# A change to a kernel

A Trainium2 kernel in Tile. Each change is traced through the code before it is run; then its result is given, and at the end why.

## The inputs

From the reference program:

~~~python
D_MODEL = 2048
BATCH = 1
SEQ = 256
DEPTH = 2
HEAD_DIM = 128
N_HEADS = D_MODEL // HEAD_DIM
A_Q_HEADS = N_HEADS // 2
A_KV_HEADS = A_Q_HEADS // 4
A_HALF_WINDOW = 128
B_HEADS = N_HEADS - A_Q_HEADS
B_CONFIGS = ((128, 1), (512, 4), (2048, 16))
C_HEADS = N_HEADS
GRID_W = 64
NA_KH = 8
NA_KW = 16
RMS_EPS = 1e-5
NEG = -1e30
A_Q_COLS = A_Q_HEADS * HEAD_DIM
A_KV_COLS = A_KV_HEADS * HEAD_DIM
B_COLS = B_HEADS * HEAD_DIM
AB_WIDTH = A_Q_COLS + B_COLS
AB_SPLITS = (A_Q_COLS,
             A_Q_COLS + A_KV_COLS,
             A_Q_COLS + 2 * A_KV_COLS,
             A_Q_COLS + 2 * A_KV_COLS + B_COLS,
             A_Q_COLS + 2 * A_KV_COLS + 2 * B_COLS,
             A_Q_COLS + 2 * A_KV_COLS + 3 * B_COLS)
AB_IN_COLS = A_Q_COLS + 2 * A_KV_COLS + 3 * B_COLS + AB_WIDTH
C_WIDTH = C_HEADS * HEAD_DIM
C_IN_COLS = 4 * C_WIDTH
DEPTH_2 = 1
POOL_WINDOWS = (2, 4, 8, 16)
POOL_GROUPS = 4
POOL_GROUP_DIM = D_MODEL // 16
GDN_HEAD_DIM = 128
GDN_CONV = 4
def setup_inputs(seed=0):
    out = dict(first_inputs(seed))
    for name, value in second_inputs(seed + 1).items():
        if name != "x":
            out[name + "_2"] = value
    return out
def setup_inputs(seed=0):
    import zlib
    import numpy as np
    out = dict(_drawn_inputs(seed))
    spreads = {}
    factors = {'ln_ab': 7.675,
     'sink_a': 4.877,
     'ln_c': 8.0,
     'rpb_c': 4.262,
     'norm1_w_2': 3.823,
     'pool_b_2': 64.0,
     'gdn_norm_w_2': 23.605,
     'lru_conv_b_2': 10.573,
     'lru_ba_2': 200.0,
     'lru_bx_2': 198.16,
     'norm2_w_2': 12.386,
     'final_norm_w_2': 22.687,
     'pool_scale_2': 7.782}
    for name, (base, spread) in spreads.items():
        noise = np.random.default_rng([zlib.crc32(name.encode()), seed]).standard_normal(out[name].shape)
        drawn = base * np.exp(spread * noise) if base else spread * noise
        out[name] = __import__('jax').numpy.asarray(drawn.astype(out[name].dtype))
    for name, factor in factors.items():
        out[name] = (out[name] * factor).astype(out[name].dtype)
    return out
~~~

## The kernel

This version passes the check below.

~~~python
from collections import deque
from contextlib import ExitStack
import numpy as np
import concourse.bass as bass
from concourse import mybir
F32 = mybir.dt.float32
F32R = mybir.dt.float32r
AF = mybir.ActivationFunctionType
ALU = mybir.AluOpType
AX = mybir.AxisListType.X
D = 2048
T = 256
P = 128
KT = D // P
HD = 128
NEG = -1e30
QK_SCALE = HD ** -0.5
GDN_H = 6
LRU_B = 6
POOL_G = 4
FF = 3 * D
FT = FF // P
PCOL = {}
_n = 0
for _name, _w in (("ln_ab", 16), ("ln_c", 16), ("ln_f", 16), ("norm1", 16), ("norm2", 16), ("fin", 16),
                  ("gconv", 72), ("lconv", 24), ("lconv_b", 6), ("lba", 6), ("lbx", 6), ("llam", 6),
                  ("pb", 4), ("psc", 4), ("fconv", 144), ("gnorm", 1)):
    PCOL[_name] = _n
    _n += _w
NP = _n
RCOL = {"sink": 0, "alog": 8, "dtb": 14}
NR = 20
CCOL = {}
_n = 0
for _name, _w in (("ident", 128), ("incl", 128), ("after", 128), ("m1", 128), ("m2", 128), ("m4", 128),
                  ("m8", 128), ("m16", 128), ("m32", 128), ("ones", 1), ("cmask", 64), ("cnt", 64)):
    CCOL[_name] = _n
    _n += _w
NCONST = _n
LEVELS = (1, 2, 4, 8, 16, 32)
ORDER_2 = [(0, 0), (1, 0), (0, 1), (1, 1), (0, 2), (3, 0), (0, 3), (3, 1), (0, 4), (3, 2), (0, 5), (1, 2), (2, 0),
           (1, 3), (2, 1), (3, 3), (2, 2), (3, 4), (2, 3), (3, 5), (1, 4), (1, 5)]
def tile_kernel(tc, a, out, upto="out"):
    nc = tc.nc
    V, S, G, PE = nc.vector, nc.scalar, nc.gpsimd, nc.tensor
    with ExitStack() as ctx:
        pool = ctx.enter_context(tc.tile_pool(name="sb", bufs=1))
        psum = ctx.enter_context(tc.tile_pool(name="ps", bufs=1, space=bass.MemoryType.PSUM))
        ctx.enter_context(tc.manual_schedule())
        counter = [0]
        NT, ND, NG = 30, 7, 14
        def sb(shape, tag, bufs=1, dtype=F32):
            counter[0] += 1
            return pool.tile(shape, dtype, tag=tag, name=f"{tag}_{counter[0]}", bufs=bufs)
        def tmp(*shape):
            t = sb([P, T], "t", NT)
            if not shape:
                return t
            return t.rearrange("p (a b) -> p a b", a=shape[0])
        phase = ctx.enter_context(ExitStack())
        att_pool = phase.enter_context(tc.tile_pool(name="att", bufs=1))
        late = {}
        def wide():
            counter[0] += 1
            return att_pool.tile([P, 2 * T + 8], F32, tag="d", name=f"d_{counter[0]}", bufs=ND)
        def gtile():
            if not late:
                phase.close()
                late["pool"] = ctx.enter_context(tc.tile_pool(name="late", bufs=1))
            counter[0] += 1
            return late["pool"].tile([P, T], F32, tag="g", name=f"g_{counter[0]}", bufs=NG)
        def ps(tag, bufs):
            counter[0] += 1
            return psum.tile([P, 2 * T], F32, tag=tag, name=f"{tag}_{counter[0]}", bufs=bufs)
        NRAW, NWHL, AHEAD, LOAD = 3, 10, 2, 4
        NQ, KQ = 4, KT // 4
        const = sb([P, NCONST], "const")
        par = sb([P, NP], "par")
        rows = sb([P, NR], "rows")
        neghalf = sb([P, 16], "neghalf")
        V.memset(neghalf, -0.5)
        S.activation(sb([P, 1], "first"), neghalf[:, :1], AF.Copy)
        def cst(name, w=P):
            return const[:, CCOL[name]:CCOL[name] + w]
        ident = cst("ident")
        ones = cst("ones", 1)
        def col(name, i=0):
            c = PCOL[name] + i
            return par[:, c:c + 1]
        def cols_of(name, n):
            return par[:, PCOL[name]:PCOL[name] + n]
        units = []
        hooks = {}
        def unit(w, hl, evac, kind="F", quick=False):
            units.append({"i": len(units), "w": w, "hl": hl, "evac": evac, "kind": kind, "quick": quick,
                          "whl": [None] * NQ})
        def at_load(f, after=0):
            hooks.setdefault(len(units) + after, []).append(f)
        def load_quarter(u, q):
            if q == 0:
                u["raw"] = sb([P, KT, P], "raw", NRAW)
            s = slice(KQ * q, KQ * (q + 1))
            nc.sync.dma_start(u["raw"][:, s, :], u["w"][:, s, :])
        def load_unit(u):
            if u["kind"] == "S":
                raw = sb([P, KT, 12], "raw12")
                nc.sync.dma_start(raw, u["w"])
            else:
                raw = sb([P, KT, P], "raw", NRAW)
                for j in range(2):
                    s = slice(j * KT // 2, (j + 1) * KT // 2)
                    nc.sync.dma_start(raw[:, s, :], u["w"][:, s, :])
            u["raw"] = raw
            for f in hooks.pop(u["i"], []):
                f()
        def split_unit(u, q):
            n = 12 if u["kind"] == "S" else P
            if u["kind"] == "S":
                w = sb([P, KQ, 2, 12], "whl12", NQ, F32R)
            else:
                w = sb([P, KQ, 2, P], "whl", NWHL, F32R)
            r = u["raw"][:, KQ * q:KQ * (q + 1), :]
            S.activation(w[:, :, 0, :], r, AF.Copy)
            V.tensor_sub(w[:, :, 1, :], r, w[:, :, 0, :].bitcast(F32))
            u["whl"][q] = w
        def mm_unit(u, q):
            if q == 0:
                u["acc"] = ps("s" if u["i"] < 2 else "t", 2) if u["i"] < 4 else ps("acc", 3)
            acc, w, hl = u["acc"], u["whl"][q], u["hl"]
            for j in range(KQ):
                k = KQ * q + j
                if u["kind"] == "F":
                    PE.matmul(acc, lhsT=w[:, j, 0, :], rhs=hl[k], start=(k == 0), stop=False)
                    PE.matmul(acc[:, T:], lhsT=w[:, j, 1, :], rhs=hl[k][:, :T], start=False, stop=(k == KT - 1))
                elif u["kind"] == "G":
                    o = acc[:, :T]
                    PE.matmul(o, lhsT=w[:, j, 0, :], rhs=hl[k][:, :T], start=(k == 0), stop=False)
                    PE.matmul(o, lhsT=w[:, j, 0, :], rhs=hl[k][:, T:], start=False, stop=False)
                    PE.matmul(o, lhsT=w[:, j, 1, :], rhs=hl[k][:, :T], start=False, stop=(k == KT - 1))
                else:
                    PE.matmul(acc[:24, :], lhsT=w[:, j, :, :], rhs=hl[k], start=(k == 0), stop=(k == KT - 1))
        tasks = []
        evacs, hold = [], []
        tasks_early = []
        def step(l):
            for g in list(l):
                if next(g, "end") == "end":
                    l.remove(g)
        def queue(pending, width, more):
            live = []
            while True:
                while pending and len(live) < width:
                    live.append(pending.popleft())
                for g in list(live):
                    if next(g, "end") == "end":
                        live.remove(g)
                if not live and not pending and not more():
                    return
                yield
        x4 = [sb([P, KQ, T], f"x{i}") for i in range(NQ)]
        x = [x4[i // KQ][:, i % KQ, :] for i in range(KT)]
        def hl_tile():
            return sb([P, 2 * T], "hl", 34, F32R)
        def make_hl(src, g):
            t = hl_tile()
            S.activation(t[:, :T], src, AF.Copy, scale=g)
            V.scalar_tensor_tensor(t[:, T:], src, g, t[:, :T].bitcast(F32), op0=ALU.mult, op1=ALU.subtract)
            return t
        def sumsq(acc, src, first, scale=1.0):
            if first:
                S.activation(acc, src, AF.Square, scale=scale)
            else:
                sq = tmp()
                S.activation(sq, src, AF.Square, scale=scale)
                V.tensor_add(acc, acc, sq)
        def token_sums(p, at, acc):
            for t in range(2):
                PE.matmul(p[:, at + t:at + t + 1], lhsT=acc[:, t * P:(t + 1) * P], rhs=ones, start=True,
                          stop=True)
        def rsqrt_cols(dst, src, scale, eps):
            V.tensor_scalar(dst, src, scale, eps, op0=ALU.mult, op1=ALU.add)
            G.tensor_tensor(dst, dst, neghalf[:, :dst.shape[-1]], op=ALU.pow)
        def spread(p, at, c):
            for t in range(2):
                PE.transpose(p[:, at + t * P:at + (t + 1) * P], c[:, t:t + 1].to_broadcast([P, P]), ident)
        def row_tile(p, at):
            r = tmp()
            S.activation(r, p[:, at:at + T], AF.Copy)
            return r
        def small(n, bufs=4):
            return sb([P, n], f"c{n}", bufs)
        def norm_task(acc, res, eps):
            yield
            p = ps("aux", 1)
            token_sums(p, 0, acc)
            res["col"] = c = small(2, 8)
            rsqrt_cols(c, p[:, :2], 1.0 / D, eps)
            yield
            yield
            p = ps("aux", 1)
            spread(p, 0, c)
            res["row"] = row_tile(p, 0)
        def product(u):
            b = tmp()
            S.activation(b, u["acc"][:, T:], AF.Copy)
            V.tensor_add(b, b, u["acc"][:, :T])
            return b
        def proj_out(u, rn):
            if u["kind"] == "G":
                b = tmp()
                V.tensor_mul(b, u["acc"][:, :T], rn["row"])
                return b
            b = product(u)
            V.tensor_mul(b, b, rn["row"])
            return b
        def transposed(src):
            p = ps("aux", 1)
            for t in range(2):
                PE.transpose(p[:, t * P:(t + 1) * P], src[:, t * P:(t + 1) * P], ident)
            return row_tile(p, 0).rearrange("p (t d) -> p t d", t=2)
        def silu2(z):
            th = tmp()
            S.activation(th, z, AF.Tanh, scale=0.5)
            V.scalar_tensor_tensor(th, th, 1.0, z, op0=ALU.add, op1=ALU.mult)
            return th
        def residual(u, i):
            if u["kind"] == "F":
                V.tensor_add(x[i], x[i], u["acc"][:, T:])
            V.tensor_add(x[i], x[i], u["acc"][:, :T])
        def conv(src, name, taps, stride, i):
            c = tmp()
            S.activation(c, src, AF.Copy, scale=col(name, (taps - 1) * stride + i))
            for d in range(1, taps):
                V.scalar_tensor_tensor(c[:, d:], src[:, :T - d], col(name, (taps - 1 - d) * stride + i), c[:, d:],
                                       op0=ALU.mult, op1=ALU.add)
                yield
            return c
        class Gated:
            def __init__(self, y, i):
                self.y, self.i = y, i
                self.zs = self.o = None
            def merge(self):
                if self.zs is not None and self.o is not None:
                    V.tensor_mul(self.o, self.o, self.zs)
                    yield
                    self.y[self.i] = make_hl(self.o, 0.5)
            def take_z(self, u, rn):
                z = proj_out(u, rn)
                yield
                self.zs = silu2(z)
                yield
                yield from self.merge()
            def take_o(self, o):
                self.o = o
                yield from self.merge()
        def head(gated, q, k, v, bias, sink=None):
            n = T + 1 if sink is not None else T
            p = ps("s", 2)
            for t in range(2):
                PE.matmul(p[:, t * T:(t + 1) * T], lhsT=q[:, t * P:(t + 1) * P], rhs=k, start=True, stop=True)
            w = wide()
            s = w[:, :2 * T + 2].rearrange("p (t s) -> p t s", t=2)
            V.scalar_tensor_tensor(s[:, :, :T], p.rearrange("p (t s) -> p t s", t=2), QK_SCALE, bias,
                                   op0=ALU.mult, op1=ALU.add)
            if sink is not None:
                for t in range(2):
                    G.tensor_copy(s[:, t, T:], sink)
            m = small(2, 8)
            V.tensor_reduce(m, s[:, :, :n], axis=AX, op=ALU.max, negate=True)
            yield
            l = small(2, 8)
            for t in range(2):
                S.activation(s[:, t, :n], s[:, t, :n], AF.Exp, bias=m[:, t:t + 1], accum_out=l[:, t:t + 1])
            V.reciprocal(l, l)
            for t in range(2):
                V.tensor_scalar(s[:, t, :T], s[:, t, :T], l[:, t:t + 1], None, op0=ALU.mult)
            yield
            yield
            pt = ps("t", 2)
            for j in range(2):
                for t in range(2):
                    PE.transpose(pt[:, j * T + t * P:j * T + (t + 1) * P], s[:, t, j * P:(j + 1) * P], ident)
            w = wide()
            ptt = w[:, :2 * T].rearrange("p (j q) -> p j q", j=2)
            S.activation(ptt, pt.rearrange("p (j q) -> p j q", j=2), AF.Copy)
            yield
            yield
            po = ps("t", 2)
            for j in range(2):
                PE.matmul(po[:, :T], lhsT=v[:, j, :], rhs=ptt[:, j, :], start=(j == 0), stop=(j == 1))
            o = row_tile(po, 0)
            yield
            yield from gated.take_o(o)
        keep = {}
        def ev_keep(key, rn):
            def f(u):
                keep[key] = proj_out(u, rn)
                return
                yield
            return f
        def ev_v(key, rn):
            def f(u):
                v = proj_out(u, rn)
                yield
                yield
                keep[key] = transposed(v)
            return f
        def ev_q(gated, rn, kk, kv, kb, sink=None):
            def f(u):
                q = proj_out(u, rn)
                yield
                yield
                tasks.append(head(gated, q, keep[kk], keep[kv], keep[kb], sink))
            return f
        def ev_z(gated, rn):
            return lambda u: gated.take_z(u, rn)
        rn_ab, rn_c, rn_f, rn_1, rn_2, rn_o = {}, {}, {}, {}, {}, {}
        hl_ab, y_ab, hl_c, y_c, hl_1, mix, hl_2 = ([None] * KT for _ in range(7))
        g_ab = [Gated(y_ab, h) for h in range(16)]
        W = a["w_ab"]
        def ab_bias(h):
            def f():
                w = wide()
                b = w[:, :2 * T].rearrange("p (t s) -> p t s", t=2)
                nc.sync.dma_start(b, a["ab_bias"][h])
                keep["bias", h] = b
            return f
        def ab_q(h):
            at_load(ab_bias(h))
            if h < 8:
                g = h // 4
                sink = rows[:, RCOL["sink"] + h:RCOL["sink"] + h + 1]
                unit(W[h], hl_ab, ev_q(g_ab[h], rn_ab, ("k", g), ("v", g), ("bias", h), sink))
            else:
                unit(W[12 + h - 8], hl_ab, ev_q(g_ab[h], rn_ab, ("k", h), ("v", h), ("bias", h)))
        def ab_z(h):
            unit(W[36 + h], hl_ab, ev_z(g_ab[h], rn_ab), quick=(h == 15))
        for g in range(2):
            unit(W[8 + g], hl_ab, ev_keep(("k", g), rn_ab))
            unit(W[10 + g], hl_ab, ev_v(("v", g), rn_ab))
            for j in range(4):
                ab_q(4 * g + j)
                if g == 1 and j > 0:
                    ab_z(j - 1)
        for h in range(8, 16):
            unit(W[20 + h - 8], hl_ab, ev_keep(("k", h), rn_ab))
            unit(W[28 + h - 8], hl_ab, ev_v(("v", h), rn_ab))
            ab_q(h)
            ab_z(h - 5)
        for h in range(11, 16):
            ab_z(h)
        def stat(name, i, scale=1.0):
            if i == 0:
                keep[name] = tmp()
            sumsq(keep[name], x[i], i == 0, scale)
        def ev_res_c(i):
            def f(u):
                residual(u, i)
                yield
                hl_c[i] = make_hl(x[i], col("ln_c", i))
                yield
                stat("ss", i)
                if i == KT - 1:
                    tasks.append(norm_task(keep["ss"], rn_c, 1e-5))
            return f
        for i in range(KT):
            unit(a["w_oab"][i], y_ab, ev_res_c(i), quick=(i == KT - 1))
        g_c = [Gated(y_c, h) for h in range(16)]
        g01 = sb([P, KT], "g01")
        dram = ctx.enter_context(tc.tile_pool(name="dram", bufs=1, space=bass.MemoryType.DRAM))
        rel = dram.tile([16, 64, 7, 64], F32, name="rel")
        def c_rel(i):
            def f():
                r = a["rpb"]
                nc.sync.dma_start(rel[:, :, i, :], bass.AP(tensor=r.tensor, offset=r.offset + (i + 4) * 31 + 15,
                                                           ap=[[465, 16], [-1, 64], [1, 64]]))
            return f
        for i in range(7):
            hooks.setdefault(20 + 2 * i, []).append(c_rel(i))
        def c_bias(h):
            def f():
                w = wide()
                for row in range(4):
                    t, r2 = row // 2, row % 2
                    nc.sync.dma_start(w[r2 * 64:(r2 + 1) * 64, t * T:(t + 1) * T],
                                      rel[h, :, 3 - row:7 - row, :].rearrange("c i w -> c (i w)"))
                b = w[:, :2 * T].rearrange("p (n w) -> p n w", n=8)
                m = cst("cmask", 64).unsqueeze(1).to_broadcast([P, 8, 64])
                keep["cb", h] = (w, b, m)
            return f
        def ev_kc(h):
            def f(u):
                keep["k", h] = proj_out(u, rn_c)
                yield
                w, b, m = keep["cb", h]
                V.tensor_add(b, b, m)
                keep["bias", h] = w[:, :2 * T].rearrange("p (t s) -> p t s", t=2)
            return f
        def ev_res_1(i):
            def f(u):
                residual(u, i)
                if i == 0:
                    V.tensor_mul(g01, cols_of("ln_f", KT), cols_of("norm1", KT))
                yield
                hl_1[i] = make_hl(x[i], g01[:, i:i + 1])
                yield
                stat("ss", i)
                yield
                stat("ss1", i, col("ln_f", i))
                if i == KT - 1:
                    tasks.append(norm_between())
            return f
        def norm_between():
            yield
            p = ps("aux", 1)
            token_sums(p, 0, keep["ss"])
            token_sums(p, 2, keep["ss1"])
            cf, c1, s1 = small(2, 8), small(2, 8), small(2, 8)
            V.tensor_scalar(s1, p[:, 2:4], 1.0 / D, None, op0=ALU.mult)
            rsqrt_cols(cf, p[:, :2], 1.0 / D, 1e-5)
            V.tensor_mul(s1, s1, cf)
            V.tensor_mul(s1, s1, cf)
            rsqrt_cols(c1, s1, 1.0, 1e-6)
            V.tensor_mul(c1, c1, cf)
            yield
            yield
            p = ps("aux", 1)
            spread(p, 0, c1)
            spread(p, T, cf)
            rn_1["col"], rn_1["row"] = c1, row_tile(p, 0)
            rn_1["res"] = row_tile(p, T)
        W = a["w_c"]
        if upto != "ab":
            lag = 3
            for h in range(16):
                at_load(c_bias(h))
                unit(W[16 + h], hl_c, ev_kc(h))
                unit(W[32 + h], hl_c, ev_v(("v", h), rn_c))
                unit(W[h], hl_c, ev_q(g_c[h], rn_c, ("k", h), ("v", h), ("bias", h)))
                if h >= lag:
                    unit(W[48 + h - lag], hl_c, ev_z(g_c[h - lag], rn_c))
            for h in range(16 - lag, 16):
                unit(W[48 + h], hl_c, ev_z(g_c[h], rn_c), quick=(h == 15))
            for i in range(KT):
                unit(a["w_oc"][i], y_c, ev_res_1(i), quick=(i == KT - 1))
        W = a["w_2"]
        if upto in ("m", "f", "out"):
            def ev_abt(u):
                acc = u["acc"]
                lh = [tmp(), tmp()]
                for i in range(2):
                    S.activation(lh[i][:24, :], acc[:24, i * T:(i + 1) * T], AF.Copy)
                yield
                yield
                p = ps("aux", 1)
                for i in range(2):
                    for t in range(2):
                        PE.transpose(p[:, 48 * i + 24 * t:48 * i + 24 * t + 24], lh[i][:24, t * P:(t + 1) * P],
                                     ident[:24, :24])
                pv = p[:, :96].rearrange("p (i t c) -> p i t c", i=2, t=2)
                ab = small(24, 2).rearrange("p (t c) -> p t c", t=2)
                S.activation(ab, pv[:, 0, :, 12:], AF.Copy)
                V.tensor_add(ab, ab, pv[:, 1, :, :12])
                V.tensor_add(ab, ab, pv[:, 0, :, :12])
                for t in range(2):
                    V.tensor_scalar(ab[:, t, :], ab[:, t, :], rn_1["col"][:, t:t + 1], None, op0=ALU.mult)
                yield
                tasks.append(gdn_small(ab))
            cc = {}
            def softplus(dst, y, shape):
                def t():
                    counter[0] += 1
                    return sb(shape, f"sp{counter[0]}")
                n, e, r, q, h = t(), t(), t(), t(), t()
                V.tensor_scalar(n, y, -1.0, None, op0=ALU.mult)
                V.tensor_tensor(n, n, y, op=ALU.min)
                S.activation(e, n, AF.Exp)
                yield
                V.tensor_scalar(r, e, 2.0, None, op0=ALU.add)
                V.reciprocal(r, r)
                yield
                V.tensor_mul(r, r, e)
                V.tensor_mul(q, r, r)
                V.tensor_scalar(h, q, 1.0 / 15, 1.0 / 13, op0=ALU.mult, op1=ALU.add)
                for d in (11, 9, 7, 5, 3, 1):
                    yield
                    V.tensor_mul(h, h, q)
                    V.tensor_scalar(h, h, 1.0 / d, None, op0=ALU.add)
                yield
                V.tensor_mul(h, h, r)
                V.tensor_scalar(n, y, 0.0, None, op0=ALU.max)
                V.scalar_tensor_tensor(dst, h, 2.0, n, op0=ALU.mult, op1=ALU.add)
            def gdn_small(ab):
                n = 2 * GDN_H
                three = [P, 2, GDN_H]
                for name in ("inc", "g", "beta", "beta_h", "wk", "kd"):
                    cc[name] = sb(three, "gs_" + name)
                dtb = rows[:, RCOL["dtb"]:RCOL["dtb"] + GDN_H].unsqueeze(1).to_broadcast(three)
                alog = rows[:, RCOL["alog"]:RCOL["alog"] + GDN_H]
                V.tensor_add(cc["inc"], ab[:, :, :GDN_H], dtb)
                yield from softplus(cc["inc"], cc["inc"], three)
                yield
                ea = sb([P, GDN_H], "gs_ea")
                S.activation(ea, alog, AF.Exp)
                S.activation(cc["beta"], ab[:, :, GDN_H:], AF.Tanh, scale=0.5)
                V.scalar_tensor_tensor(cc["inc"], cc["inc"], -1.0, ea.unsqueeze(1).to_broadcast(three),
                                       op0=ALU.mult, op1=ALU.mult)
                V.tensor_scalar(cc["beta"], cc["beta"], 0.5, 0.5, op0=ALU.mult, op1=ALU.add)
                V.tensor_scalar(cc["beta_h"], cc["beta"], 0.5, None, op0=ALU.mult)
                yield
                yield
                p = ps("aux", 1)
                PE.matmul(p[:, :n], lhsT=cst("incl"), rhs=cc["inc"].rearrange("p t h -> p (t h)"), start=True, stop=True)
                PE.matmul(p[:, n:2 * n], lhsT=cst("after"), rhs=cc["inc"].rearrange("p t h -> p (t h)"),
                          start=True, stop=True)
                pv = p[:, :2 * n].rearrange("p (k t h) -> p k t h", k=2, t=2)
                S.activation(cc["g"], pv[:, 0], AF.Copy)
                S.activation(cc["wk"], pv[:, 0], AF.Exp)
                S.activation(cc["kd"], pv[:, 1], AF.Exp)
                V.tensor_mul(cc["wk"], cc["wk"], cc["beta"])
            g_g = [Gated(mix, POOL_G + h) for h in range(GDN_H)]
            g_l = [None] * LRU_B
            gdn_wait = deque()
            gdn_left = [GDN_H]
            def ev_gconv(key, which, h):
                def f(u):
                    b = proj_out(u, rn_1)
                    yield
                    c = yield from conv(b, "gconv", 4, 18, which * GDN_H + h)
                    yield
                    keep[key, h] = silu2(c)
                    if which == 2:
                        yield
                        gdn_left[0] -= 1
                        gdn_wait.append(gdn(h))
                        if h == 0:
                            tasks.append(queue(gdn_wait, 2, lambda: gdn_left[0] > 0))
                return f
            def two(tile):
                return tile.rearrange("p (t c) -> p t c", t=2)
            def half(tile, b, which):
                return tile.rearrange("p (n two b) -> p n two b", two=2, b=b)[:, :, which, :]
            def gdn(h):
                tg = "s" if h % 2 == 0 else "t"
                def pt():
                    return ps(tg, 2)
                def hcol(name, t):
                    return cc[name][:, t, h:h + 1]
                kp, qp, vp = keep["gk", h], keep["gq", h], keep["gv", h]
                sk, sq = tmp(), tmp()
                S.activation(sk, kp, AF.Square)
                S.activation(sq, qp, AF.Square)
                yield
                yield
                p = pt()
                token_sums(p, 0, sk)
                token_sums(p, 2, sq)
                r4 = small(4, 6)
                rsqrt_cols(r4, p[:, :4], 1.0, 4e-6)
                q2 = small(2, 8)
                p = pt()
                for t in range(2):
                    PE.transpose(p[:, t * P:(t + 1) * P], vp[:, t * P:(t + 1) * P], ident)
                rv = gtile()
                for t in range(2):
                    S.activation(rv[:, t * P:(t + 1) * P], p[:, t * P:(t + 1) * P], AF.Copy, scale=hcol("beta_h", t))
                yield
                yield
                p = pt()
                spread(p, 0, r4[:, :2])
                for t in range(2):
                    PE.transpose(p[:, T + t * P:T + (t + 1) * P], hcol("g", t).to_broadcast([P, P]), ident)
                kn = gtile()
                V.tensor_mul(kn, kp, p[:, :T])
                e, eg = gtile(), tmp()
                for t in range(2):
                    s = slice(t * P, (t + 1) * P)
                    S.activation(e[:, s], p[:, T + t * P:T + (t + 1) * P], AF.Relu, scale=-1.0, bias=hcol("g", t))
                S.activation(eg, p[:, T:], AF.Exp)
                S.activation(e, e, AF.Exp, scale=-1.0)
                V.tensor_mul(q2, r4[:, 2:4], r4[:, 2:4])
                yield
                egl = small(4, 6)
                V.tensor_copy(egl, eg.rearrange("p (j c) -> p j c", c=64)[:, :, 63])
                V.tensor_mul(two(e), two(e), cst("incl").unsqueeze(1).to_broadcast([P, 2, P]))
                yield
                p = pt()
                for t in range(2):
                    s = slice(t * P, (t + 1) * P)
                    PE.transpose(p[:, s], kn[:, s], ident)
                rk, kd = gtile(), gtile()
                for t in range(2):
                    s = slice(t * P, (t + 1) * P)
                    S.activation(rk[:, s], p[:, s], AF.Copy, scale=hcol("wk", t))
                    S.activation(kd[:, s], p[:, s], AF.Copy, scale=hcol("kd", t))
                qd = gtile()
                V.tensor_mul(qd, qp, eg)
                yield
                p = pt()
                for t in range(2):
                    s = slice(t * P, (t + 1) * P)
                    PE.matmul(p[:, T + t * P:T + (t + 1) * P], lhsT=kn[:, s], rhs=qp[:, s], start=True, stop=True)
                    PE.transpose(p[:, s], hcol("beta", t).to_broadcast([P, P]), ident)
                at = gtile()
                V.tensor_mul(at, p[:, T:], e)
                V.tensor_mul(e, e, p[:, :T])
                yield
                yield
                p = pt()
                for t in range(2):
                    s = slice(t * P, (t + 1) * P)
                    PE.matmul(p[:, s], lhsT=kn[:, s], rhs=kn[:, s], start=True, stop=True)
                V.tensor_mul(e, e, p[:, :T])
                def level(b, o=None):
                    o = tmp() if o is None else o
                    V.tensor_mul(two(o), two(e), cst(f"m{b}").unsqueeze(1).to_broadcast([P, 2, P]))
                    return o
                ti, wi = level(1, gtile()), tmp()
                V.scalar_tensor_tensor(two(ti), two(ti), -1.0, ident.unsqueeze(1).to_broadcast([P, 2, P]),
                                       op0=ALU.mult, op1=ALU.add)
                yield
                yield
                p = pt()
                for t in range(2):
                    s = slice(t * P, (t + 1) * P)
                    PE.transpose(p[:, s], ti[:, s], ident)
                S.activation(wi, p[:, :T], AF.Copy)
                o = level(2)
                yield
                yield
                for b in LEVELS[1:]:
                    p = pt()
                    for t in range(2):
                        s = slice(t * P, (t + 1) * P)
                        PE.matmul(p[:, s], lhsT=o[:, s], rhs=wi[:, s], start=True, stop=True)
                    xx = row_tile(p, 0)
                    if b < 32:
                        o = level(2 * b)
                    yield
                    p = pt()
                    for t in range(2):
                        s = slice(t * P, (t + 1) * P)
                        d = slice(t * 64, (t + 1) * 64)
                        PE.matmul(p[:, d].rearrange("p (n b) -> p n b", b=b), lhsT=xx[:, s],
                                  rhs=half(ti[:, s], b, 1), start=True, stop=True)
                        if b < 32:
                            d = slice(P + t * 64, P + (t + 1) * 64)
                            PE.matmul(p[:, d].rearrange("p (n b) -> p n b", b=b), lhsT=ti[:, s],
                                      rhs=half(xx[:, s], b, 0), start=True, stop=True)
                    if b < 32:
                        v = half(wi, b, 0)
                        V.tensor_sub(v, v, p[:, P:T].rearrange("p (n b) -> p n b", b=b))
                    v = half(ti, b, 1)
                    V.tensor_sub(v, v, p[:, :P].rearrange("p (n b) -> p n b", b=b))
                    yield
                p = pt()
                for t in range(2):
                    s = slice(t * P, (t + 1) * P)
                    PE.matmul(p[:, s], lhsT=rk[:, s], rhs=ti[:, s], start=True, stop=True)
                nw = gtile()
                S.activation(nw, p[:, :T], AF.Copy, scale=-1.0)
                yield
                yield
                st, vn, oo = None, tmp(2), tmp(2)
                for j in range(4):
                    t, r = j // 2, slice(j % 2 * 64, j % 2 * 64 + 64)
                    cs = slice(j * 64, (j + 1) * 64)
                    p = pt()
                    PE.matmul(p[r, :P], lhsT=ti[:, cs], rhs=rv[:, t * P:(t + 1) * P], start=True, stop=(j == 0))
                    if j > 0:
                        PE.matmul(p[r, :P], lhsT=nw[:, cs], rhs=st, start=False, stop=True)
                    S.activation(vn[r, t, :], p[r, :P], AF.Copy)
                    yield
                    if j == 0:
                        yield
                    p = pt()
                    if j > 0:
                        PE.matmul(p[r, :P], lhsT=qd[:, cs], rhs=st, start=True, stop=False)
                    PE.matmul(p[r, :P], lhsT=at[r, cs], rhs=vn[r, t, :], start=(j == 0), stop=True)
                    if j < 3:
                        PE.matmul(p[:, P:T], lhsT=kd[r, t * P:(t + 1) * P], rhs=vn[r, t, :], start=True, stop=True)
                    if j == 0:
                        st = sb([P, P], "gdn_state", 4)
                        S.activation(st, p[:, P:T], AF.Copy)
                    elif j < 3:
                        s2 = sb([P, P], "gdn_state", 4)
                        V.scalar_tensor_tensor(s2, st, egl[:, j:j + 1], p[:, P:T], op0=ALU.mult, op1=ALU.add)
                        st = s2
                    S.activation(oo[r, t, :], p[r, :P], AF.Copy)
                    yield
                ms = small(2, 8)
                sq = tmp(2)
                for t in range(2):
                    S.activation(sq[:, t, :], oo[:, t, :], AF.Square, accum_out=ms[:, t:t + 1])
                yield
                V.tensor_mul(ms, ms, q2)
                rsqrt_cols(ms, ms, 1.0 / (HD * HD), 1e-6)
                yield
                yield
                V.scalar_tensor_tensor(ms, ms, HD ** -0.5, r4[:, 2:4], op0=ALU.mult, op1=ALU.mult)
                yield
                for t in range(2):
                    S.activation(oo[:, t, :], oo[:, t, :], AF.Copy, scale=ms[:, t:t + 1])
                yield
                yield
                yield
                p = pt()
                for t in range(2):
                    PE.transpose(p[:, t * P:(t + 1) * P], oo[:, t, :], ident)
                y = tmp()
                S.activation(y, p[:, :T], AF.Copy, scale=col("gnorm"))
                yield
                yield from g_g[h].take_o(y)
            lru_c = {}
            def lru_small():
                y, sp = sb([P, LRU_B], "ls_y"), sb([P, LRU_B], "ls_sp")
                V.tensor_scalar(y, cols_of("llam", LRU_B), -1.0, None, op0=ALU.mult)
                yield from softplus(sp, y, [P, LRU_B])
                lru_c["m"] = sb([P, LRU_B], "ls_m")
                V.tensor_scalar(lru_c["m"], sp, -2.0, None, op0=ALU.mult)
                lru_c["m2"] = sb([P, LRU_B], "ls_m2")
                V.tensor_scalar(lru_c["m2"], sp, -4.0, None, op0=ALU.mult)
                for n in ("lba", "lbx"):
                    lru_c[n] = sb([P, LRU_B], "ls_" + n)
                    V.tensor_scalar(lru_c[n], cols_of(n, LRU_B), 0.5, None, op0=ALU.mult)
            def lru_load(j):
                def f():
                    w = tmp(2)
                    nc.sync.dma_start(w[:, 0, :], a["lru_wa"][j])
                    nc.sync.dma_start(w[:, 1, :], a["lru_wx"][j])
                    keep["lw", j] = w
                return f
            def ev_xr(j):
                def f(u):
                    b = proj_out(u, rn_1)
                    yield
                    c = yield from conv(b, "lconv", 4, LRU_B, j)
                    V.tensor_scalar(c, c, col("lconv_b", j), None, op0=ALU.add)
                    yield
                    yield
                    yield
                    tasks.append(lru_gates(j, c))
                return f
            def lru_gates(j, xc):
                w = keep["lw", j]
                p = ps("aux", 1)
                for i in range(2):
                    PE.matmul(p[:, i * T:(i + 1) * T], lhsT=w[:, i, :], rhs=xc, start=True, stop=True)
                tr, ti = tmp(), tmp()
                m, m2 = lru_c["m"][:, j:j + 1], lru_c["m2"][:, j:j + 1]
                S.activation(tr, p[:, :T], AF.Tanh, scale=0.5, bias=lru_c["lba"][:, j:j + 1])
                S.activation(ti, p[:, T:], AF.Tanh, scale=0.5, bias=lru_c["lbx"][:, j:j + 1])
                yield
                w = tmp()
                S.activation(w, tr, AF.Exp, scale=m2, bias=m2)
                S.activation(tr, tr, AF.Tanh, scale=m, bias=m)
                V.scalar_tensor_tensor(ti, ti, 1.0, xc, op0=ALU.add, op1=ALU.mult)
                yield
                b = tmp()
                V.scalar_tensor_tensor(b, w, 1.0, ti, op0=ALU.add, op1=ALU.mult)
                V.tensor_scalar(tr, tr, -0.25, 1e-30, op0=ALU.mult, op1=ALU.max)
                yield
                first = small(1, 8)
                V.tensor_scalar(first, ti[:, :1], 0.5, None, op0=ALU.mult)
                keep["lru", j] = (tr, w, b, first)
                if j % 3 == 2:
                    yield
                    for i in range(j - 2, j + 1):
                        S.activation(keep["lru", i][0], keep["lru", i][0], AF.Sqrt)
                    for i in range(j - 2, j + 1):
                        tr, w, b, first = keep["lru", i]
                        V.tensor_mul(b, b, tr)
                        V.tensor_copy(b[:, :1], first)
                        yield
                        hh = tmp()
                        V.tensor_tensor_scan(hh, w, b, initial=0.0, op0=ALU.mult, op1=ALU.add)
                        yield
                        yield from g_l[i].take_o(hh)
            class GatedGelu(Gated):
                def take_z(self, u, rn):
                    g = proj_out(u, rn)
                    yield
                    c = tmp()
                    S.activation(c, g, AF.Square, scale=0.044715 ** 0.5)
                    V.scalar_tensor_tensor(c, c, 1.0, g, op0=ALU.add, op1=ALU.mult)
                    yield
                    S.activation(c, c, AF.Tanh, scale=(2.0 / np.pi) ** 0.5)
                    V.scalar_tensor_tensor(c, c, 1.0, g, op0=ALU.add, op1=ALU.mult)
                    self.zs = c
                    yield
                    yield from self.merge()
            for j in range(LRU_B):
                g_l[j] = GatedGelu(mix, POOL_G + GDN_H + j)
            def pool_load(g):
                def f():
                    w = sb([P, P], "pool_w", 3)
                    nc.sync.dma_start(w, a["pool_w"][g])
                    keep["pw", g] = w
                return f
            def ev_pool(g):
                def f(u):
                    x0 = proj_out(u, rn_1)
                    yield
                    c = x0
                    for i in range(g + 1):
                        n = 1 << i
                        d = tmp()
                        S.activation(d[:, :n], c[:, :n], AF.Copy)
                        V.tensor_add(d[:, n:], c[:, n:], c[:, :T - n])
                        c = d
                    e = small(16, 2)
                    V.tensor_mul(e, c[:, :16], const[:, CCOL["cnt"] + 16 * g:CCOL["cnt"] + 16 * (g + 1)])
                    V.scalar_tensor_tensor(c, c, 1.0 / (2 << g), x0, op0=ALU.mult, op1=ALU.subtract)
                    V.tensor_sub(c[:, :16], e, x0[:, :16])
                    yield
                    yield
                    tasks.append(pool_out(g, c))
                return f
            def pool_out(g, d):
                p = ps("aux", 1)
                PE.matmul(p[:, :T], lhsT=keep["pw", g], rhs=d, start=True, stop=True)
                y = tmp()
                V.tensor_scalar(y, p[:, :T], col("pb", g), col("psc", g), op0=ALU.add, op1=ALU.mult)
                yield
                mix[g] = make_hl(y, 1.0)
            tasks_early.append(lru_small)
            for h0 in range(0, GDN_H, 2):
                for which, key, w0 in ((1, "gk", 10), (0, "gq", 4), (2, "gv", 16)):
                    for h in (h0, h0 + 1):
                        if (which, h) == (1, 1):
                            unit(a["w_abt"], hl_1, ev_abt, "S")
                        unit(W[w0 + h], hl_1, ev_gconv(key, which, h), "G")
            def xr(j):
                at_load(lru_load(j), 2)
                unit(W[28 + j], hl_1, ev_xr(j), "G")
            def gdn_z(h):
                unit(W[22 + h], hl_1, ev_z(g_g[h], rn_1), "G", quick=(h == GDN_H - 1))
            def pools(g):
                at_load(pool_load(g), 2)
                unit(W[g], hl_1, ev_pool(g), "G")
            def gr(j):
                unit(W[34 + j], hl_1, ev_z(g_l[j], rn_1), "G")
            for f, i in ORDER_2:
                (xr, gdn_z, pools, gr)[f](i)
            def ev_res_2(i):
                def f(u):
                    V.scalar_tensor_tensor(x[i], x[i], col("ln_f", i), rn_1["res"], op0=ALU.mult, op1=ALU.mult)
                    residual(u, i)
                    yield
                    hl_2[i] = make_hl(x[i], col("norm2", i))
                    yield
                    stat("ss", i)
                    if i == KT - 1:
                        tasks.append(norm_task(keep["ss"], rn_2, 1e-6))
                return f
            for i in range(KT):
                unit(a["w_o2"][i], mix, ev_res_2(i), quick=(i == KT - 1))
        if upto in ("f", "out"):
            hid = [[None] * KT for _ in range(FT // KT)]
            def ev_gate(i):
                def f(u):
                    b = proj_out(u, rn_2)
                    yield
                    c = yield from conv(b, "fconv", 3, FT, i)
                    yield
                    S.activation(c, c, AF.Gelu_apprx_tanh)
                    V.tensor_mul(c, c, rn_2["row"])
                    keep["gate", i] = c
                return f
            def ev_val(i):
                def f(u):
                    b = product(u)
                    V.tensor_mul(b, b, keep["gate", i])
                    yield
                    hid[i // KT][i % KT] = make_hl(b, 1.0)
                return f
            def ev_down(g, i):
                def f(u):
                    residual(u, i)
                    if g == FT // KT - 1:
                        yield
                        stat("ss", i)
                        yield
                        if upto == "out":
                            S.activation(x[i], x[i], AF.Copy, scale=col("fin", i))
                        if i == KT - 1:
                            tasks.append(finish_out())
                    return
                    yield
                return f
            def finish_out():
                p = ps("aux", 1)
                token_sums(p, 0, keep["ss"])
                c = small(2, 8)
                rsqrt_cols(c, p[:, :2], 1.0 / D, 1e-6)
                p = ps("s", 2)
                spread(p, 0, c)
                if upto == "out":
                    r = p[:, :T].unsqueeze(1).to_broadcast([P, KQ, T])
                    for q in range(NQ):
                        V.tensor_mul(x4[q], x4[q], r)
                        nc.sync.dma_start(out[:, KQ * q:KQ * (q + 1), :], x4[q])
                return
                yield
            def up(i):
                unit(a["w_up"][i], hl_2, ev_gate(i))
                unit(a["w_up"][FT + i], hl_2, ev_val(i), quick=(i == FT - 1))
            for g in range(FT // KT):
                for i in range(KT * g + (1 if g else 0), KT * (g + 1)):
                    up(i)
                if KT * (g + 1) < FT:
                    up(KT * (g + 1))
                for i in range(KT):
                    unit(a["w_dn"][g * KT + i], hid[g], ev_down(g, i), quick=(g == FT // KT - 1 and i == KT - 1))
        nc.sync.dma_start(cols_of("ln_ab", KT), a["par"][:, :KT])
        for q in range(NQ):
            nc.sync.dma_start(x4[q], a["x"][:, KQ * q:KQ * (q + 1), :])
            load_quarter(units[0], q)
            load_quarter(units[1], q)
        for u in units[2:LOAD]:
            load_unit(u)
            if u["i"] == 2:
                nc.sync.dma_start(const, a["const"])
                nc.sync.dma_start(par[:, KT:], a["par"][:, KT:])
                r = a["rowpar"]
                nc.sync.dma_start(rows, bass.AP(tensor=r.tensor, offset=r.offset, ap=[[0, P], [1, NR]]))
        for q in range(NQ):
            for i in range(KQ * q, KQ * (q + 1)):
                hl_ab[i] = make_hl(x[i], col("ln_ab", i))
            for u in units[:2]:
                split_unit(u, q)
                mm_unit(u, q)
        for q in range(NQ):
            split_unit(units[2], q)
        def first_norm():
            for i in range(KT):
                stat("ss", i)
                yield
            yield
            yield from norm_task(keep["ss"], rn_ab, 1e-5)
        tasks.append(first_norm())
        for f in tasks_early:
            hold.append(f())
        last, held = None, deque()
        for n, u in enumerate(units + [None]):
            if n + LOAD < len(units):
                load_unit(units[n + LOAD])
            for q in range(NQ):
                step(tasks)
                if u is not None and n >= 2:
                    mm_unit(u, q)
                if q == 0 and last is not None:
                    held.append(last)
                if held and "row" in rn_ab:
                    done = held.popleft()
                    evacs.append(done["evac"](done))
                    tasks.extend(hold)
                    hold.clear()
                    while done["quick"] and evacs:
                        step(evacs)
                step(evacs)
                if 2 < n + AHEAD < len(units):
                    split_unit(units[n + AHEAD], q)
            last = u
        while tasks or evacs:
            step(tasks)
            step(evacs)
        if upto != "out":
            for i in range(KT):
                nc.sync.dma_start(out[:, i, :], x[i])
def tiles(w):
    k, n = w.shape
    return np.ascontiguousarray(w.reshape(k // P, P, n // P, P).transpose(2, 1, 0, 3))
def cols(v):
    return v.reshape(-1, P).T
def shape_constants():
    c = {}
    pos = np.arange(T)
    rel = pos[None, :] - pos[:, None]
    slopes = np.exp2(-8.0 * np.arange(1, 17, dtype=np.float32) / np.float32(16)).astype(np.float32)
    dist = np.abs(rel).astype(np.float32)
    n = (np.abs(rel) <= 64) * 1.0 + ((rel % 4 == 0) & (np.abs(rel) <= 256)) + ((rel % 16 == 0) & (np.abs(rel) <= 1024))
    with np.errstate(divide="ignore"):
        logn = np.log(n)
    b = np.zeros((16, T, T), np.float32)
    for h in range(16):
        v = -slopes[h] * dist
        b[h] = np.where(np.abs(rel) <= 128, v, NEG) if h < 8 else np.where(n > 0, v + logn, NEG)
    c["ab_bias"] = np.ascontiguousarray(b.reshape(16, 2, P, T).transpose(0, 2, 1, 3))
    k = np.zeros((P, NCONST), np.float32)
    k[:, CCOL["ident"]:CCOL["ident"] + P] = np.eye(P)
    k[:, CCOL["ones"]] = 1.0
    s, t = np.arange(P)[:, None], np.arange(P)[None, :]
    same = s // 64 == t // 64
    k[:, CCOL["incl"]:CCOL["incl"] + P] = same & (s <= t)
    k[:, CCOL["after"]:CCOL["after"] + P] = same & (s > t)
    for b in LEVELS:
        c0 = CCOL[f"m{b}"]
        k[:, c0:c0 + P] = (s // (2 * b) == t // (2 * b)) & (s // b % 2 == 0) & (t // b % 2 == 1)
    cq, w = np.arange(P)[:, None] % 64, np.arange(64)[None, :]
    start = np.clip(cq - 8, 0, 48)
    k[:, CCOL["cmask"]:CCOL["cmask"] + 64] = np.where((w >= start) & (w < start + 16), 0.0, NEG)
    for g, win in enumerate((2, 4, 8, 16)):
        k[:, CCOL["cnt"] + 16 * g:CCOL["cnt"] + 16 * (g + 1)] = 1.0 / np.minimum(np.arange(16) + 1, win)
    c["const"] = k
    return c
def layout(i):
    f = {n: np.asarray(v) for n, v in i.items()}
    out = {"x": np.ascontiguousarray(f["x"].reshape(T, KT, P).transpose(2, 1, 0))}
    out["w_ab"] = tiles(f["w_in_ab"][0])
    out["w_oab"] = tiles(f["w_out_ab"][0])
    out["w_c"] = tiles(f["w_in_c"][0])
    out["w_oc"] = tiles(f["w_out_c"][0])
    out["rpb"] = np.ascontiguousarray(f["rpb_c"][0])
    w = f["w_in_2"][0]
    ab = POOL_G * P + 4 * GDN_H * P
    out["w_2"] = np.concatenate([tiles(w[:, :ab]), tiles(w[:, ab + 2 * GDN_H:])], axis=0)
    out["w_abt"] = np.ascontiguousarray(w[:, ab:ab + 2 * GDN_H].reshape(KT, P, 2 * GDN_H).transpose(1, 0, 2))
    out["w_o2"] = tiles(f["w_out_2"][0])
    out["w_up"] = tiles(f["ffn_up_2"][0])
    dn = f["ffn_down_2"][0]
    out["w_dn"] = np.concatenate([tiles(dn[g * D:(g + 1) * D]) for g in range(FF // D)], axis=0)
    out["lru_wa"] = np.ascontiguousarray(f["lru_wa_2"][0])
    out["lru_wx"] = np.ascontiguousarray(f["lru_wx_2"][0])
    out["pool_w"] = np.ascontiguousarray(f["pool_w_2"][0])
    p = {"ln_ab": f["ln_ab"][0], "ln_c": f["ln_c"][0], "ln_f": f["ln_f"], "norm1": f["norm1_w_2"][0],
         "norm2": f["norm2_w_2"][0], "fin": f["final_norm_w_2"], "gconv": f["gdn_conv_w_2"][0].reshape(-1),
         "lconv": f["lru_conv_w_2"][0].reshape(-1), "lconv_b": f["lru_conv_b_2"][0], "lba": f["lru_ba_2"][0],
         "lbx": f["lru_bx_2"][0], "llam": f["lru_lambda_2"][0], "pb": f["pool_b_2"][0].reshape(-1),
         "psc": f["pool_scale_2"][0], "fconv": f["ffn_conv_w_2"][0].reshape(-1), "gnorm": f["gdn_norm_w_2"][0]}
    out["par"] = np.ascontiguousarray(np.concatenate([cols(p[n]) for n in PCOL], axis=1))
    out["rowpar"] = np.concatenate([f["sink_a"][0], f["gdn_a_log_2"][0], f["gdn_dt_bias_2"][0]])
    out.update(shape_constants())
    return out
def kernel(**inputs):
    import concourse.bacc as bacc
    import concourse.tile as tile
    from concourse.bass_utils import run_bass_kernel_spmd
    arrays = layout(inputs)
    nc = bacc.Bacc("TRN2", target_bir_lowering=False, num_devices=1)
    args = {n: nc.dram_tensor(n, v.shape, mybir.dt.from_np(v.dtype), kind="ExternalInput").ap()
            for n, v in arrays.items()}
    out = nc.dram_tensor("out", (P, KT, T), F32, kind="ExternalOutput").ap()
    with tile.TileContext(nc) as tc:
        tile_kernel(tc, args, out)
    r = run_bass_kernel_spmd(nc, [arrays], core_ids=[0])
    got = r.results[0]["out"]
    return np.ascontiguousarray(got.transpose(2, 1, 0)).reshape(1, T, D)
~~~

## The check

Each version is built for the chip and then run in the instruction-level simulator with its race detector on. The run must end, and the outputs must be finite and agree with the reference within bounds. A version can fail by a data race, a semaphore race, a deadlock, NaN or inf, wrong values, a read of memory that it has not written, or a refusal by the build. The simulator fills memory that was never written with NaN and refuses most reads of bytes that still belong to an earlier tile. Tile gives a tile its slot at its first write; tiles of one tag take their slots in the order in which the code first writes them, while other ready work may be reordered; a deadlock over slots is found when the kernel is built.

## Change 1, to the kernel above

~~~diff
--- before.py
+++ after.py
@@ -935,7 +935,9 @@
         def first_norm():
             for i in range(KT):
                 stat("ss", i)
-                yield
+                if i % 2 == 1:
+                    yield
+            yield
             yield
             yield from norm_task(keep["ss"], rn_ab, 1e-5)
         tasks.append(first_norm())
@@ -951,7 +953,7 @@
                     mm_unit(u, q)
                 if q == 0 and last is not None:
                     held.append(last)
-                if held and "row" in rn_ab:
+                if held and "row" in rn_ab and (q % 2 == 0 or len(held) > 4):
                     done = held.popleft()
                     evacs.append(done["evac"](done))
                     tasks.extend(hold)
~~~

### Trace

1. Hunk 1: `first_norm` now yields only after odd `i`, with one extra `yield` before `norm_task`. It touches `x`, tag `t` (`ss`, `sq`), then `aux`, `c2` and `rn_ab`. Hunk 2: a pop from `held` now needs `q % 2 == 0 or len(held) > 4`. It touches the issue time of every evacuation, so PSUM tags `s`, `t`, `acc` and SBUF tags `d`, `t`.

2. Norm timing, with n.q as the step. `stat` handles i=0,1 at 0.0, a middle pair 6,7 at 0.3, and 14,15 at 1.3. The two plain yields end steps 2.0 and 2.1, and the first yield of `norm_task` ends 2.2. `token_sums` and `rsqrt_cols` are issued at 2.3, and `spread` and `row_tile` at 3.1. The old code reached `row` at 5.0. All 16 squares are still added before `token_sums`. `x`, `const` and `par` have their DMAs written in the prologue, so nothing unwritten is read. `keep["ss"]` is created at i=0 as before.

3. Are units popped before their banks are wanted? `held` receives u0 at 1.0, u1 at 2.0 and u2 at 3.0. At 3.1 the row exists, but q is odd and the length is 3, so there is no pop. Pops: u0 3.2, u1 4.0, u2 4.2, u3 5.0, u4 5.2, u5 6.0, u6 7.0. From then on each unit is appended and popped at q=0.

4. PSUM `acc` has 3 buffers: u4, u5, u6, then u7 writes first at 7.0. u4's only PSUM reads are in `proj_out`, run by `step(evacs)` at 5.2. u8 at 8.0 needs u5, read at 6.0. u9 at 9.0 needs u6, read at 7.0. In steady state un at n.0 follows u(n-3) at (n-2).0. The `len(held) > 4` arm is never needed; the backlog peaks at 3.

5. Tags `s` and `t` hold u0,u1 and u2,u3. The u2 evacuation steps at 4.2, 4.3 and 5.0, where it appends head 0, which first runs at 5.1. By then u0 and u1 have been read (3.2, 4.0). Head 0 takes `t` at 6.0, after u2 and u3 were read (4.2, 5.0). Its `po` at 6.2 follows a `pt` already copied out.

6. Does a head find its k and v? `("k", 0)` is set at 3.2. The v evacuation starts at 4.0 and `transposed` runs at 4.2, well before 5.1. The single `aux` bank was read by `row_tile` at 3.1. For group 1, k is at 7.0, v completes at 8.2, and q4 is popped at 9.0 with its head at 9.3.

7. Tag `d`, 7 slots. Biases 0..3 arrive by n=1, b4 at 4.0 and b5 at 5.0: six live. Head 0's scores at 5.1 make seven, then b0 is free. Head 1 at 5.3 makes seven again, then b1 is free. At 6.0 head 0's scores are read by the transposes before `ptt` is written, leaving six. Head 2 at 6.1 makes seven, then b2 is free. At 6.2 `ptt` 0 is read by `po`, and head 1 swaps scores for `ptt`: five live. Head 3 at 6.3 makes six, then five. b6 loads at 7.0 with five live. Seven is never exceeded. This count relies on slots being taken from a free pool rather than strictly rotated; the allocator's code is not printed.

8. Tag `t`, 30 slots: the backlog of `proj_out` results is smaller than before, since heads start two steps or more apart. Attention outputs wait for the same z units (u10 popped at 11.0, and so on), so their number is not raised materially. For `c2`, 8 slots, each head's `m` and `l` are read out one step after allocation, and `rn_ab["col"]` is last read by `spread`.

9. Could a `quick` unit miss its pop at odd q? Quick units are late, with `held` empty beforehand, so append and pop both occur at q=0. The closing `None` pass appends the last unit at q=0 and pops it there, so nothing is lost. `while done["quick"] and evacs` drains as before.

10. `hold` starts `lru_small` at 3.2 instead of 5.0. It reads only `par` columns and writes tags of its own; its results are used far later. No engine, operand or shape changes, and the added squares use the same ScalarE and VectorE forms with dependencies tracked by the tiles.

11. Weighing: no fault was found. The riskiest point is tag `d` reaching seven live tiles at 5.1, 5.3 and 6.1; it closes because `V.scalar_tensor_tensor(s[:, :, :T], ...)` is each bias's last read. The reuse of u4's bank closes at 5.2. The forecast is a pass, with slight doubt over slot rotation.

Verdict before the run: it passes the check (chance of passing: 88 in 100).

### Result

The version passed the check.

## Why change 1 passed

A near version deadlocked:

~~~text
DeadlockException: Deadlock detected!
Tile acc_126_627 (needed by I-628, InstMatmult from kernel.py::133) is waiting for a slot of tag 'acc' of pool 'ps' (bufs=3); all of that tag's slots are held by acc_115_555, acc_85_429, acc_94_485.
Tile raw_140_710 (needed by I-711, InstDMACopy from kernel.py::112) is waiting for a slot of tag 'raw' of pool 'sb' (bufs=3); all of that tag's slots are held by raw_114_550, raw_124_620, raw_92_480.
If the tiles on a line above must be live at the same time, raise bufs= for their tag or give some of them another tag.
  line 1045, in kernel: with tile.TileContext(nc) as tc:
~~~

From that version to this one:

~~~diff
--- before.py
+++ after.py
@@ -936,5 +936,6 @@
             for i in range(KT):
                 stat("ss", i)
-                yield
+                if i % 2 == 1:
+                    yield
             yield
             yield
@@ -953,5 +954,5 @@
                 if q == 0 and last is not None:
                     held.append(last)
-                if held and "row" in rn_ab and (q % 2 == 0 or len(held) < 2):
+                if held and "row" in rn_ab and (q % 2 == 0 or len(held) > 4):
                     done = held.popleft()
                     evacs.append(done["evac"](done))
~~~

`acc` has 3 buffers, and u7's first matmul is written at 7.0, before that step's evacuation. It therefore needs u4 read earlier, or at least by reads that do not stand behind work waiting for TensorE instructions written after that matmul. With the shorter `first_norm`, `row` exists at 3.1 and the even-q pops take u0 at 3.2, u1 at 4.0, u2 at 4.2, u3 at 5.0 and u4 at 5.2. `if i % 2 == 1:` before `yield` is what gives this lead; `len(held) > 4` never fires, since the backlog peaks at 3.

In the near version the loop yields 16 times, so `row` appears at 5.1 with five units held. `len(held) < 2` is false there, and the pops fall at 5.2, 6.0, 6.2, 7.0 and 7.2, the last being u4. `mm_unit(u, q)` for u7 comes first at 7.0; head 0's score matmul at 7.1 is behind it on TensorE, and the `V.scalar_tensor_tensor` that reads those scores is ahead of u4's read on VectorE. The message matches: acc_126 waits on acc_85, acc_94 and acc_115, by the allocation order u7 on u4, u5 and u6. The raw_140 wait is likely a consequence.

The deciding rule comes from the code, `bufs` 3 and the written order, together with the message. In the passing kernel `row` came at 5.0 and every q popped, which put u4 at 6.0.

On a chip. No chip run of this version is shown, and a pass in the simulator leaves that open.

The trace in hindsight. The forecast was right. Step 4 decided it, on the pop times of step 3, which recount correctly. Step 8 is false in "each head's `m` and `l` are read out one step after allocation": `l` is allocated and read by `V.reciprocal` and `tensor_scalar` in the same step; only `m` waits one. Step 10 is false in "starts `lru_small` at 3.2 instead of 5.0": `tasks.extend(hold)` follows `step(tasks)`, so it first runs at 3.3 instead of 5.1. Neither changes the verdict. Step 7 rested on the unprinted slot allocator and step 8's "not raised materially" on a guess; the pass settles both for the build.

To carry over. When a change delays or thins evacuations in a hand-ordered schedule, list the step at which each accumulator is read and compare it with the step at which the unit `bufs` later first writes that tag, counting the start-up backlog and the order inside one step.
